# A change to a kernel

A Trainium2 kernel in raw Bass. Each change is traced through the code before it is run; then its result is given, and at the end why.

## The inputs

From the reference program:

~~~python
D_MODEL = 1024
BATCH = 1
SEQ = 256
DEPTH = 2
CHUNK = 64
EPS = 1e-6
N_A = DEPTH // 2
N_B = DEPTH - N_A
A_CHUNK = 128
A_DFF = 2 * D_MODEL
A_GROUPS = 8
A_GROUP_DIM = A_DFF // A_GROUPS
B_HEADS = 16
B_HEAD_DIM = D_MODEL // B_HEADS
N_LEFT_CHUNKS = 8
BAND = (N_LEFT_CHUNKS + 1) * CHUNK
MAX_REL = 256
ATTN_SCALE = B_HEAD_DIM ** -0.5
NEG_INF = -1e30
FFN_HIDDEN = -(-8 * D_MODEL // (3 * 256)) * 256
DEPTH_2 = 1
MEM_LEN = 256
HEAD_DIM = 64
NSA_HEADS = 8
NSA_KV_HEADS = 2
NSA_GROUP = NSA_HEADS // NSA_KV_HEADS
SB_HEADS = 8
MIX_WIDTH = (NSA_HEADS + SB_HEADS) * HEAD_DIM
CMP_LEN = 32
CMP_STRIDE = 16
CMP_HIDDEN = 256
SEL_BLOCK = 64
SEL_TOPK = 16
WINDOW = 512
Q_BLOCK = 128
ROT_DIM = HEAD_DIM // 4
ROPE_THETA = 500000.0
MEM_HEADS = 4
D_FF = 2816
NORM_EPS = 1e-6
NEG = -1e30
FORCE_SCORE = 1e4
KV_W = NSA_KV_HEADS * HEAD_DIM
IN_COLS = sum(IN_SPLITS)
_drawn_inputs = setup_inputs
def setup_inputs(seed=0):
    out = dict(first_inputs(seed))
    for name, value in second_inputs(seed + 1).items():
        if name != "x":
            out[name + "_2"] = value
    return out
def setup_inputs(seed=0):
    import zlib
    import numpy as np
    out = dict(_drawn_inputs(seed))
    spreads = {}
    factors = {'a_sgu_norm': 5.47,
     'kv_norm': 8.0,
     'b_norm': 8.0,
     'b_rel_bias': 5.303,
     'ffn_norm': 2.988,
     'nsa_q_norm_2': 8.0,
     'nsa_kc_norm_2': 8.0,
     'nsa_ks_norm_2': 8.0,
     'nsa_kw_norm_2': 8.0,
     'cmp_pos_k_2': 8.0,
     'cmp_pos_v_2': 3.128,
     'mem_x_norm_2': 8.0,
     'mem_kv_norm_2': 8.0,
     'mem_q_norm_2': 8.0,
     'mem_k_norm_2': 8.0,
     'ffn2_norm_2': 3.257}
    for name, (base, spread) in spreads.items():
        noise = np.random.default_rng([zlib.crc32(name.encode()), seed]).standard_normal(out[name].shape)
        drawn = base * np.exp(spread * noise) if base else spread * noise
        out[name] = __import__('jax').numpy.asarray(drawn.astype(out[name].dtype))
    for name, factor in factors.items():
        out[name] = (out[name] * factor).astype(out[name].dtype)
    return out
~~~

## The kernel

This version passes the check below. Parts that the changes do not touch are left out, as marked.

~~~python
from collections import deque
from contextlib import ExitStack
import concourse.bass as bass
import numpy as np
from concourse import mybir
ACT = mybir.ActivationFunctionType
ALU = mybir.AluOpType
AX = mybir.AxisListType
F32 = mybir.dt.float32
F32R = mybir.dt.float32r
I32 = mybir.dt.int32
D = 1024
# ... lines 13 to 23 left out
class Queues:
# ... lines 25 to 28 left out
    def put(self, eng, fn, after=(), signal=True):
# ... lines 30 to 35 left out
    def pe(self, fn, after=(), signal=False):
        return self.put("pe", fn, after, signal)
    def act(self, fn, after=()):
        return self.put("act", fn, after)
    def dve(self, fn, after=()):
        return self.put("dve", fn, after)
    def pool(self, fn, after=()):
        before = [(self.sem["pool"], self.n["pool"], "pool")] if self.n["pool"] else []
        return self.put("pool", fn, [*after, *before])
    def dma(self, fn, sem, value, after=()):
        self.q["sp"].append((tuple(after), fn, sem, 16))
        return (sem, value, sem.name)
    def now(self):
        return [(self.sem[e], n, e) for e, n in self.n.items() if n]
    def run(self, eng, e):
        seen = {}
        for after, fn, sem, inc in self.q[eng]:
            for s, value, key in after:
                if seen.get(key, 0) < value:
# ... lines 55 to 61 left out
class Weights:
    def __init__(self, Q, raw, raw_sem, half_sem, slots, units):
        self.Q, self.raw, self.raw_sem, self.half_sem, self.units = Q, raw, raw_sem, half_sem, units
        self.free = deque((s, ()) for s in slots)
# ... lines 66 to 74 left out
    def load(self):
# ... lines 76 to 89 left out
        dst = self.raw[r][:, 1024 * half:1024 * half + cols]
        self.loaded[i] = self.Q.dma(lambda e: e.dma_start(dst, ap), sem, value, after)
# ... lines 92 to 94 left out
    def slot(self):
        for f in self.free:
# ... lines 97 to 103 left out
    def begin(self):
# ... lines 105 to 108 left out
        self.free.remove(f)
# ... lines 110 to 113 left out
        t_hi = self.Q.act(lambda e: e.activation(hi[:, 0:cols], raw, ACT.Copy), [self.loaded[i], *last_use])
        self.begun.append((i, f, t_hi))
        return True
    def end(self):
        if not self.begun:
            return
        i, f, t_hi = self.begun.popleft()
        cols = self.units[i][1]
        raw = self.raw_of(i)
        (hi, lo), last_use = f
        t_lo = self.Q.dve(
            lambda e: e.tensor_tensor(lo[:, 0:cols], raw, hi[:, 0:cols].bitcast(F32), ALU.subtract),
            [self.loaded[i], *last_use, t_hi],
        )
        n, half = self.place[i]
        self.raw_read[n % NRAW] += [t_hi, t_lo]
        self.ready.append((hi, lo, (t_hi, t_lo), f[0], cols))
        if i >= HALVES or half:
            self.load()
    def take(self):
        if not self.ready and not self.begun:
            self.begin()
        if not self.ready:
            self.end()
        return self.ready.popleft()
    def release(self, unit, last_use):
        self.free.append((unit[3], (last_use,)))
    def give(self, slot, last_use):
        self.extra = slot
        self.free.append((slot, tuple(last_use)))
    def lend(self):
        slot, last_use = self.free.popleft()
        return slot, last_use
    def withdraw(self):
        f = next(f for f in self.free if f[0] is self.extra)
        self.free.remove(f)
        return list(f[1])
def block(nc, io, out, upto=99):
    ctx = ExitStack()
    sem = lambda name: ctx.enter_context(nc.semaphore(name))
    Q = Queues(sem)
    base = 16512
    K = 1024
# ... lines 157 to 167 left out
    off += 8 * K
    xT = (at("xThi", [128, 8, 256], F32R, off), at("xTlo", [128, 8, 256], F32R, off + 8 * K))
    off += 16 * K
    junk = at("junk", [128, D], F32, off)
    tmp = [at(f"tmp{h}", [128, 4, 128], F32, off + 4 * K + 2 * K * h) for h in range(2)]
    off += 8 * K
    ident = at("ident", [128, 128], F32, off)
    iota_t = at("iota_t", [128, 128], I32, off + 512)
    gains = at("gains", [128, 88], F32, off + 1024)
    stats = at("stats", [128, 608], F32, off + 1376)
    bsp = at("bsp", [128, 8], F32, off + 3808)
    off += 3840
    slot5 = off
    slot(5, off)
    own = off + 16 * K
    END = 229368 - base
    PS = [ctx.enter_context(nc.psum_tensor(f"ps{i}", [128, 512], F32)) for i in range(8)]
# ... lines 185 to 190 stand in the diff
        assert n_stat[0] <= 608
        return stats[:, n_stat[0] - n:n_stat[0]]
    def flat(a):
        return a[:, :, :].rearrange("p a b -> p (a b)")
    def half_of(parts, t):
        return [a[:, :, 128 * t:128 * t + 128] for a in parts]
    t_iota = Q.pool(lambda e: e.iota(iota_t[:, :], [[1, 128]], base=0, channel_multiplier=-1))
    t_ident = Q.pool(lambda e: e.tensor_scalar(ident[:, :], iota_t[:, :], 0.0, None, op0=ALU.is_equal), [t_iota])
    mhalf = stat()
    t_mhalf = Q.pool(lambda e: e.memset(mhalf, -0.5))
    first_use = stat()
    Q.act(lambda e: e.activation(first_use, mhalf, ACT.Gelu), [t_mhalf])
    def load(dst, src, name, after=()):
        s = sem("ld_" + name)
        return Q.dma(lambda e: e.dma_start(dst, src), s, 16, after)
    xin = io["x"].rearrange("(t p) d -> t p d", p=128)
    def load_x(t, h):
# ... lines 208 to 247 left out
    W = Weights(Q, raw, [sem(f"raw{i}") for i in range(NRAW)], [sem(f"raw_half{i}") for i in range(HALVES // 2)], slots[:5], units)
# ... lines 249 to 253 left out
    def mm(ps, w, m, start, stop, after=(), signal=False):
        return Q.pe(lambda e: e.matmul(ps, w, m, start=start, stop=stop), after, signal)
    def three(ps, a, b, start, stop, after=(), signal=False):
        mm(ps, a[0], b[0], start, False, after)
        mm(ps, a[0], b[1], False, False)
        return mm(ps, a[1], b[0], False, stop, signal=signal)
    def transposes(bank, srcs, after):
        tok = None
# ... lines 262 to 271 left out
    def square_sum(src, cols, after):
        ss = stat()
        tok = Q.act(lambda e: e.activation(junk[:, 0:cols], src, ACT.Square, accum_out=ss), [*after, *junk_free])
# ... lines 275 to 285 left out
    def scaled_half(t, h, bank, t_t, g, t_g, parts, free):
        hi, lo = (a[:, 4 * h:4 * h + 4, 128 * t:128 * t + 128] for a in parts)
# ... lines 288 to 293 left out
        ps_free[bank] = [t_m]
        yield
        t_hi = Q.act(lambda e: e.activation(hi, tmp[h][:, :, :], ACT.Copy), [t_m, *free])
        yield
        t_lo = Q.dve(lambda e: e.tensor_tensor(lo, tmp[h][:, :, :], hi.bitcast(F32), ALU.subtract), [t_m, t_hi, *free])
        tmp_free[h] = [t_lo]
        return [t_hi, t_lo]
    def scaled_steps(t, banks, t_t, g, t_g, parts, free):
        halves = [scaled_half(t, h, banks[h], t_t[h], g, t_g, parts, free) for h in range(2)]
        for s in halves:
            next(s)
        ready = []
        for s in halves:
            yield
            next(s)
# ... lines 309 to 313 left out
    def residual_half(t, h, t_d, bank, factor):
        xs = x[t][:, 512 * h:512 * h + 512]
        ps = PS[bank][:, :]
        if factor == 1.0:
            tok = Q.dve(lambda e: e.tensor_tensor(xs, ps, xs, ALU.add), [t_d, t_x[t][h]])
        else:
            tok = Q.dve(lambda e: e.scalar_tensor_tensor(out=xs, in0=ps, scalar=factor, in1=xs, op0=ALU.mult, op1=ALU.add), [t_d, t_x[t][h]])
        ps_free[bank] = [tok]
        t_x[t][h] = tok
    def residual(t, t_d, banks, factor):
        for h in range(2):
            residual_half(t, h, t_d[h], banks[h], factor)
    def project(bank, parts, ready, pair, cols=512, kts=range(8), last=False):
        ps = PS[bank][:, 0:cols]
        n = pair[0][4] // cols
        for kt in kts:
# ... lines 330 to 336 left out
            done_with = last and kt % n == n - 1
            tok = three(ps, [a[:, kt, :] for a in parts], b, kt == 0, kt == 7, after, kt == 7 or done_with)
# ... lines 339 to 341 left out
    def project_T(bank, parts, ready, pair, cols, first, n):
        for i in range(n):
            ps = PS[bank][:, 256 * i:256 * i + 256]
            for kt in range(8):
                u = pair[kt // 4]
                c = cols * (kt % 4) + first + 128 * i
# ... lines 348 to 350 left out
                tok = three(ps, [u[p][:, c:c + 128] for p in range(2)], [a[:, kt, :] for a in parts], kt == 0, kt == 7, after, i == n - 1 and kt == 7)
# ... lines 352 to 354 left out
    def project_steps(bank, parts, ready, pair, cols=512, n=2):
        for kt in range(0, 8, n):
            if kt:
                yield
            tok = project(bank, parts, ready, pair, cols, range(kt, kt + n))
        return tok
    def now(steps):
        while True:
            try:
                next(steps)
            except StopIteration as stop:
                return stop.value
    def ahead(steps, n):
        for _ in range(n):
            next(steps, None)
    def down_bank(h, bank, hT, t_h, us, kts, first, last):
        for i, kt in enumerate(kts):
            u = us[kt // 2]
            b = [u[p][:, D * (kt % 2) + 512 * h:D * (kt % 2) + 512 * h + 512] for p in range(2)]
            after = [*t_h, *(ps_free[bank] if first else ())] if i == 0 else []
            if i == 0 or kt % 2 == 0:
                after += [*u[2]]
            tok = three(PS[bank][:, :], [a[:, kt, :] for a in hT], b, first and i == 0, last and i == len(kts) - 1, after, i == len(kts) - 1)
        return tok
    def down(banks, hT, t_h, us, kts, first, last):
        return [down_bank(h, banks[h], hT, t_h, us, kts, first, last) for h in range(2)]
    def sums_of_x1(banks, hT, t_h, us, kts, first, done_with, at_last=None):
        n = len(kts) // 2
        down_bank(0, banks[0], hT, t_h, us, kts[:n], first, False)
        yield
        toks = [down_bank(0, banks[0], hT, t_h, us, kts[n:], False, True)]
# ... lines 386 to 388 left out
        toks.append(down_bank(1, banks[1], hT, t_h, us, kts, first, True))
        drop(done_with, toks[1])
        return toks
    class End:
        def __init__(self, t_d0, tail, banks, factor, spare=DB[0], long=False):
            self.t_d0, self.tail, self.banks, self.factor, self.spare, self.long = t_d0, tail, banks, factor, spare, long
    def norm_of(t, t_turned):
        return rms(t)
    def enter(end, wants, first, norm=norm_of):
        banks = XB, end.spare
        ready, r = [[], []], [None, None]
        residual(0, end.t_d0, end.banks[0], end.factor)
# ... lines 401 to 406 left out
        else:
# ... lines 408 to 415 left out
            residual(1, t_d, end.banks[1], end.factor)
        r[0] = norm(0, t_t[0][1])
        if end.long:
            first(range(0, 2), *r[0], ready[0][0])
            t_d = now(end.tail)
            residual(1, t_d, end.banks[1], end.factor)
            first(range(2, 4), *r[0], ready[0][0])
        else:
            first(range(0, 4), *r[0], ready[0][0])
        t_t.append(turn_x(1, banks[1]))
        ready[1].append(scaled_xT(1, banks[1], t_t[1], *wants(1)))
        first(range(4, 8), *r[0], ready[0][0])
        r[1] = norm(1, t_t[1][1])
        return [(*r[t], ready[t]) for t in range(2)], banks, t_t
    def split_evac(ps, dst, after, free):
        hi, lo = dst
        t_hi = Q.act(lambda e: e.activation(hi, ps, ACT.Copy), [*after, *free])
        t_lo = Q.dve(lambda e: e.tensor_tensor(lo, ps, hi.bitcast(F32), ALU.subtract), [*after, *free, t_hi])
        return [t_hi, t_lo]
# ... lines 435 to 452 left out
    def gmlp():
# ... lines 454 to 479 left out
        ub_free, ssv, t_v, t_wsp = [[], []], [None, None], [None, None], [None, None]
        def spatial_weights(t):
# ... lines 482 to 484 left out
            t_hi = Q.act(lambda e: e.activation(hi, junk[:, :], ACT.Copy), [t_m])
            t_lo = Q.dve(lambda e: e.tensor_tensor(lo, junk[:, :], hi.bitcast(F32), ALU.subtract), [t_m, t_hi])
            junk_free[:] = [t_lo]
            return [t_hi, t_lo]
        def warm(n):
            for _ in range(n):
                mm(PS[7][:, 0:128], ident[:, :], ident[:, :], True, True, [t_ident])
# ... lines 492 to 505 left out
        pair = [W.take(), W.take()]
        project(GB[0], half_of(xT, 0), ready, pair, 512, range(4))
        t_t = turn_x(1, DB[0])
        pair += [W.take(), W.take()]
        t_p0 = [project(GB[0], half_of(xT, 0), ready, pair, 512, range(4, 8))]
        ready = scaled_xT(1, DB[0], t_t, gain(0), t_gain, xT, [])
        pr.append((*rms(1), ready))
        t_p0.append(project(GB[1], half_of(xT, 1), ready, pair, last=True))
        W.begin()
        for c in range(4):
            if c:
                pair = [W.take(), W.take()]
            if c == 1:
# ... lines 519 to 521 left out
                t_gs.update({i: load_gs(i) for i in range(2)})
            for t in range(2):
                r, t_r, ready = pr[t]
                bank = GB[t]
                t_p = project(bank, half_of(xT, t), ready, pair, last=t) if c else t_p0[t]
# ... lines 527 to 533 left out
                t_hi = Q.act(lambda e, hi=hi, g=g: e.activation(hi, g, ACT.Copy), [t_g])
                ss, t_ss = square_sum(g, 512, [t_g])
                t_lo = Q.dve(lambda e, hi=hi, lo=lo, g=g: e.tensor_tensor(lo, g, hi.bitcast(F32), ALU.subtract), [t_g, t_hi])
                ub_free[t] = [t_lo, t_ss]
# ... lines 538 to 542 left out
                t_v[t] = [t_hi, t_lo]
# ... lines 544 to 553 left out
        def u_project(c, t, pair, t_gs):
            r, t_r, ready = pr[t]
            bank = GB[t]
            t_p = project(bank, half_of(xT, t), ready, pair, last=t)
            for g in range(2):
                vs = [a[:, 512 * c + 256 * g:512 * c + 256 * g + 256] for a in vparts[t]]
                t_sp = three(PS[sp_bank][:, 256 * g:256 * g + 256], [a[:, 2 * c + g, :] for a in wsp[t]], vs, True, True,
                             [*t_v[t], *t_wsp[t], *ps_free[sp_bank]] if g == 0 else (), g == 1)
# ... lines 562 to 564 left out
            t_m = Q.dve(lambda e: e.tensor_tensor(m, PS[sp_bank][:, :], gs[c % 2][:, :], ALU.mult), [t_sp, t_gs, *tmp_free[t]])
# ... lines 566 to 573 left out
        def u_turn(t, t_uv):
            t_t = transposes(turn_bank, [ub[t][:, 128 * i:128 * i + 128] for i in range(4)], [t_uv])
            ub_free[t] = [t_t]
            t_uvT[t] = split_evac(PS[turn_bank][:, :], [flat(a) for a in uvT[t]], [t_t], uvT_free[t])
            ps_free[turn_bank] = t_uvT[t]
        uv, t_d = [None, None], [None, None]
        for c in range(4):
            pair = [W.take(), W.take()]
            _, uv[0] = u_project(c, 0, pair, t_gs[c])
            W.end()
            if c > 0:
                u_turn(1, uv[1])
                dn = [W.take(), W.take()]
                t_d[0] = down(DB[0], uvT[0], t_uvT[0], dn, range(4), c == 1, False)
# ... lines 588 to 595 left out
            if c > 0:
                t_d[1] = down(DB[1], uvT[1], t_uvT[1], dn, range(4), c == 1, False)
# ... lines 598 to 601 left out
        xT_free[:] = [[t_p], [t_p]]
# ... lines 603 to 605 left out
        dn = [W.take(), W.take()]
        t_d0 = down(DB[0], uvT[0], t_uvT[0], dn, range(4), False, True)
        return End(t_d0, sums_of_x1(DB[1], uvT[1], t_uvT[1], dn, range(4), False, dn, W.end), DB, 1.0)
    def ffn(k, end, done, wants, factor, norm=norm_of, hook=None):
# ... lines 610 to 615 left out
        def gated(t, t_p, r, t_r):
            bank = GB[t]
            t_s = Q.act(lambda e: e.activation(sil[t][:, :], PS[bank][:, 0:256], ACT.Silu, scale=r), [t_p, t_r, *sil_free[t]])
            t_h = Q.dve(lambda e: e.scalar_tensor_tensor(out=hid[t][:, :], in0=PS[bank][:, 256:512], scalar=r, in1=sil[t][:, :], op0=ALU.mult, op1=ALU.mult),
# ... lines 620 to 623 left out
        def turn(t):
            t_t = transposes(XB[t], [hid[t][:, 128 * i:128 * i + 128] for i in range(2)], [t_hid[t]])
            hid_free[t] = [t_t]
            t_hT[t] = split_evac(PS[XB[t]][:, 0:256], [flat(a) for a in hT[t]], [t_t], hT_free[t])
            ps_free[XB[t]] = t_hT[t]
        pair = []
        def first(kts, r, t_r, ready):
            if kts[0] % 4 == 0:
                pair.append(W.take())
# ... lines 633 to 635 left out
        pr, _, _ = enter(end, wants, first, norm)
        for c in range(FFN_CHUNKS):
            if c > 0:
                pair = [W.take(), W.take()]
                gated(0, project(GB[0], half_of(xT, 0), pr[0][2][0], pair), *pr[0][:2])
                turn(1)
                dn = [W.take()]
                t_d[0] = down(DB[0], hT[0], t_hT[0], dn, range(2), c == 1, False)
# ... lines 644 to 647 left out
            t_p = project(GB[1], half_of(xT, 1), pr[1][2][0], pair, last=True)
# ... lines 649 to 653 left out
            if c > 0:
                t_d[1] = down(DB[1], hT[1], t_hT[1], dn, range(2), c == 1, False)
# ... lines 656 to 659 left out
        xT_free[:] = [[t_p], [t_p]]
# ... lines 661 to 663 left out
        dn = [W.take()]
        t_d0 = down(DB[0], hT[0], t_hT[0], dn, range(2), False, True)
        return End(t_d0, sums_of_x1(DB[1], hT[1], t_hT[1], dn, range(2), False, dn), DB, factor)
    def attention(end, done, done_own):
# ... lines 668 to 682 left out
        oT = (at("a_oThi", [128, 8, 256], F32R, o), at("a_oTlo", [128, 8, 256], F32R, o + 8 * K))
# ... lines 684 to 691 left out
        def load_bias(g):
            b = bias[g % 2]
            src = bass.AP(tensor=io["rel"].tensor, offset=513 * 4 * g + 129, ap=[[1, 128], [513, 4], [1, 256]])
            t = Q.dma(lambda e: e.dma_start(b[:, :, :], src), sem_b[g % 2], 16 * (g // 2 + 1), [*done, *bias_free[g % 2]])
# ... lines 696 to 698 left out
        def keep_v(g, t, t_p):
            bank = GB[t]
            t_e = Q.act(lambda e: e.activation(V[t][:, 512 * g:512 * g + 512], PS[bank][:, :], ACT.Copy, scale=pr[t][0]), [t_p, pr[t][1], *done])
# ... lines 702 to 705 left out
        def project_kq(g, what, pair, bank):
            dst, free, parts, scale = (kT, kT_free, xT, rb) if what == "k" else (qT, qT_free, qx, rb8)
            ready = [[*a, *b] for a, b in zip(*(p[2][what == "q"] for p in pr))]
            t_p = yield from project_T(bank, parts, ready, pair, 512, 256 * (g % 2), 2)
            d = dst[g % 2]
            t_e = Q.dve(lambda e: e.tensor_tensor(d[:, :, :], PS[bank][:, :].rearrange("p (a b) -> p a b", a=2),
                                                  scale[:, :].unsqueeze(1).to_broadcast([128, 2, 256]), ALU.mult), [t_p, *t_rb, *free[g % 2]])
# ... lines 713 to 718 left out
        def scores(g):
# ... lines 720 to 725 left out
            for i in range(0, 4, 2):
                mx = stat(4)
                for part in range(2):
                    for j in (i, i + 1):
# ... lines 730 to 733 left out
                        tok = mm(PS[bank][:, cols[part][0]], q, k, True, True, [t_kT[g], t_qT[g], *ps_free[bank]] if part == 0 else (), part == 1)
# ... lines 735 to 759 left out
        O_bank = 7
        t_o = {}
        def mix(g, fill):
            t_pt = {}
            def turn(j):
# ... lines 765 to 768 left out
                put = (lambda e: e.activation(flat(d), PS[bank][:, 0:384], ACT.Copy)) if j % 2 else (
                    lambda e: e.tensor_copy(flat(d), PS[bank][:, 0:384]))
                t_pt[j] = (Q.act if j % 2 else Q.dve)(put, [t_t, *PT_free[j % 2]])
                ps_free[bank] = [t_pt[j]]
            def pv(h):
                p = PT[h % 2]
                v = [V[t][:, 256 * g + 64 * h:256 * g + 64 * h + 64] for t in range(2)]
                ps = PS[O_bank][64 * (h % 2):64 * (h % 2) + 64, 256 * (h // 2):256 * (h // 2) + 256]
                mm(ps[:, 0:128], v[0], p[:, 2, :], True, True, [t_pt[h], t_V[0][g // 2], t_V[1][g // 2], *(ps_free[O_bank] if h == 0 else ())])
                mm(ps[:, 128:256], v[0], p[:, 0, :], True, False)
                tok = mm(ps[:, 128:256], v[1], p[:, 1, :], False, True, (), True)
# ... lines 780 to 793 left out
            t_o[g] = split_evac(PS[O_bank][:, :], [a[:, 2 * g:2 * g + 2, :].rearrange("p a b -> p (a b)") for a in oT], [tok], done)
            ps_free[O_bank] = t_o[g]
        def pair_of():
            return [W.take(), W.take()]
        pair_v = pair_of()
        def first(kts, r, t_r, ready):
            first.t_p = project(GB[0], half_of(xT, 0), ready, pair_v, 512, kts)
        W.begin()
        W.begin()
        pr, banks, t_t = enter(end, with_gain(1), first)
# ... lines 804 to 807 left out
        keep_v(0, 0, first.t_p)
# ... lines 809 to 827 left out
        def others():
            pk, pq = pair_k, pair_q
            for g in range(1, 4):
# ... lines 831 to 840 left out
                if g == 3:
                    W.give(slots[5], [t])
                    xT_free[:] = [[t], [t]]
                yield
            for u in range(2):
                for g0, g1 in ((0, 2), (2, 3)):
                    while len(wo) < g1:
                        wo.append(W.take())
                    for h in range(2):
                        for g in range(g0, g1):
                            t = down_bank(h, O_banks[u][h], half_of(oT, u), t_o[g], wo, range(2 * g, 2 * g + 2), g == 0, False)
                            if u and h:
                                W.release(wo[g], t)
                            yield
        wo = []
        O_banks = ((0, 1), (4, 5))
# ... lines 857 to 869 left out
        wo.append(W.take())
        W.pump(2)
        W.begin()
        t_d0 = [down_bank(h, O_banks[0][h], half_of(oT, 0), t_o[3], wo, range(6, 8), False, True) for h in range(2)]
        return End(t_d0, sums_of_x1(O_banks[1], half_of(oT, 1), t_o[3], wo, range(6, 8), False, wo[3:]), O_banks, 1.0, (6, 7))
# ... lines 875 to 953 left out
    def head_rms(a, n, scratch, after, rows=128, scratch_free=()):
# ... lines 955 to 960 left out
    def head_norm(a, n, g, t_g, scratch, after, rows=128, scratch_free=()):
# ... lines 962 to 966 left out
    def rope(a, n, cs, scratch, after, rows=128):
# ... lines 968 to 973 left out
    def gain_rows(dst, name, after):
        return load(dst, io[name].unsqueeze(0).to_broadcast([128, 64]), name, after)
    def mem_keys(done):
        t_g = gain_rows(M.gmk[:, :], "mem_k_norm", done)
        t_gq = gain_rows(M.gmq[:, :], "mem_q_norm", done)
        t_g = Q.pool(lambda e: e.tensor_tensor(M.gmk[:, :], M.gmk[:, :], M.gmq[:, :], ALU.mult), [t_g, t_gq])
# ... lines 980 to 990 left out
        pair = [W.take(), W.take()]
        t_n = []
        for t in range(2):
# ... lines 994 to 996 left out
            t_e = Q.act(lambda e, t=t, r=r, bank=bank: e.activation(M.kv[t][:, :], PS[bank][:, 0:256], ACT.Copy, scale=r), [t_p, t_r, *done])
            M.t_vm = Q.act(lambda e, t=t, r=r, bank=bank: e.activation(M.vm[t][:, :], PS[bank][:, 256:512], ACT.Copy, scale=r), [t_p, t_r, *done])
# ... lines 999 to 1011 left out
    def final_norm(done):
# ... lines 1013 to 1022 left out
        return norm, lambda t: (gg, t_gg, xT, xT_free[t])
    def mixer(end):
# ... lines 1025 to 1033 left out
        oT = (put("oThi", [128, 4, 256], F32R), put("oTlo", [128, 4, 256], F32R))
# ... lines 1035 to 1058 left out
        CA = put("CA", [128, 4, 128])
# ... lines 1060 to 1076 left out
        def pair_of():
            return [W.take(), W.take()]
        t_E1, t_E2, t_G, t_QK = [None] * 2, [None] * 2, [None] * 2, [[], []]
        pair = pair_of()
        def keep(t, dst, cols, t_p):
            bank = GB[t]
            r, t_r, _ = pr[t]
            tok = Q.act(lambda e: e.activation(dst, PS[bank][:, 0:cols], ACT.Copy, scale=r), [t_p, t_r, *done_own])
            ps_free[bank] = [tok]
            return tok
        def first(kts, r, t_r, ready):
            first.t_p = project(GB[0], half_of(xT, 0), ready, pair, 512, kts)
        t_CA = []
        def turn_c(t):
            bank = XB[t]
            twice = tmp[t][:, :, :].rearrange("p a (b d) -> p a b d", b=2)
            t_2 = Q.act(lambda e: e.activation(twice, E1[t][:, 0:256].rearrange("p (a d) -> p a d", a=4).unsqueeze(2).to_broadcast([128, 4, 2, 64]), ACT.Copy),
                        [t_E1[t], *tmp_free[t]])
# ... lines 1095 to 1098 left out
            for par in range(2):
                p = slice(64 * par, 64 * par + 64)
                tok = Q.act(lambda e, p=p, par=par: e.activation(CA[p, :, 64 * t:64 * t + 64], v[p, :, :, par], ACT.Copy), [t_t, *done_own])
            ps_free[bank] = [tok]
            t_CA.append(tok)
        def flat_blocks(kv):
            Ff = junk[:, 0:480].rearrange("p (j c) -> p j c", j=16)
            for h in range(2):
                src = bass.AP(tensor=CA[:, :, :].tensor, offset=CA[:, 2 * kv + h, :].offset, ap=[CA[:, :, :].ap[0], [1, 16], [8, 15]])
                t_f = Q.dve(lambda e, h=h, src=src: e.tensor_tensor(Ff[:, :, 15 * h:15 * h + 15], src, pe_[:, kv, :].unsqueeze(2).to_broadcast([128, 16, 15]), ALU.add),
                            [t_CA[0], t_CA[1], t_pe, *junk_free])
            hi, lo = F[kv]
            t_hi = Q.act(lambda e: e.activation(hi[:, :, :], Ff, ACT.Copy), [t_f, *done_mem])
            t_lo = Q.dve(lambda e: e.tensor_tensor(lo[:, :, :], Ff, hi[:, :, :].bitcast(F32), ALU.subtract), [t_f, t_hi, *done_mem])
            junk_free[:] = [t_lo]
            return [t_hi, t_lo]
# ... lines 1115 to 1126 left out
        def compress_out(kv, t_g, bank):
# ... lines 1128 to 1132 left out
            for i in range(2):
                tok = mm(PS[bank][0:30, 256:320], H1T[:, i, :], w2[:, kv, i, :], i == 0, i == 1, [t_e, t_w2] if i == 0 else (), i == 1)
# ... lines 1135 to 1149 left out
        def norm_qk(t):
# ... lines 1151 to 1153 left out
            junk_free[:] = [next(steps)]
# ... lines 1155 to 1159 left out
        def turn_qk(t):
# ... lines 1161 to 1163 left out
            t_qnT[t] = Q.act(lambda e: e.activation(qnT[:, :, cs], PS[XB[0]][:, :].rearrange("p (a b) -> p a b", a=4), ACT.Copy, scale=0.125), [t_t, *done_own])
            ps_free[XB[0]] = [t_qnT[t]]
            t_t = transposes(XB[1], [a[:, 8 + 2 * i:10 + 2 * i, :].rearrange("p h d -> p (h d)") for i in range(2)], t_QK[t])
            t_KT[t] = Q.act(lambda e: e.activation(KT[:, :, cs], PS[XB[1]][:, 0:256].rearrange("p (a b) -> p a b", a=2), ACT.Copy), [t_t, *done_own])
            ps_free[XB[1]] = [t_KT[t]]
        t_sT = {}
        def project_s(what, i, pair):
            bank = GB[i]
            dst, scale = (sT[0], rb8) if what == "q" else (sT[1], rb)
            ready = [[*a, *b] for a, b in zip(pr[0][2][0], pr[1][2][0])]
            t_p = yield from project_T(bank, xT, ready, pair, 512, 256 * i, 2)
            t_sT[what, i] = Q.dve(lambda e: e.tensor_tensor(dst[:, 2 * i:2 * i + 2, :], PS[bank][:, :].rearrange("p (a b) -> p a b", a=2),
# ... lines 1176 to 1178 left out
        t_SV = [None, None]
        def project_sv(t, pair):
            t_p = project(GB[t], half_of(xT, t), pr[t][2][0], pair)
            t_SV[t] = keep(t, SV[t][:, :], 512, t_p)
            return t_p
        def stick_scores(f, banks):
            zm = ZM[f]
            tok = [None, None]
            for j in range(2):
# ... lines 1188 to 1191 left out
                mm(ps[:, 0:256], k[:, 0:128], q[:, 0:256], True, True, deps)
                tok[j] = mm(ps[:, 256:384], k[:, 128:256], q[:, 128:256], True, True, (), True)
            return tok
        def stick_logs(f, banks, tok, free):
            zm = ZM[f]
            ev = []
            for j in range(2):
                ev.append(Q.dve(lambda e, j=j: e.tensor_tensor(zm[:, j, :], PS[banks[j]][:, 0:384], flat(M.strict), ALU.add), [tok[j], *M.t_const, *free]))
                ps_free[banks[j]] = [ev[-1]]
            z, e_ = flat(zm), flat(L[f])
            return Q.act(lambda e: e.activation(e_, z, ACT.Abs), [*ev, *lent[1]])
        t_L, t_a = [None] * 4, {}
        def stick_softplus(fs, t_a):
            for func, scale, bias in ((ACT.Exp, -1.0, 0.0), (ACT.Ln, 1.0, 1.0)):
                for f in fs:
                    e_ = flat(L[f])
                    t_a[f] = Q.act(lambda e, e_=e_, func=func, scale=scale, bias=bias: e.activation(e_, e_, func, scale=scale, bias=bias), [t_a[f]])
            yield
# ... lines 1210 to 1216 stand in the diff
        def nsa_scores(f, j, turn=None):
            mx, nm, sm, rc = stat(6), stat(6), stat(6), stat(6)
            p = slice(64 * j, 64 * j + 64)
            for n, (cs, bk, ps_, tq, what) in enumerate(pieces):
                q = qnT[p, f, 128 * tq:128 * tq + 128]
                k = kcT[p, 0:30] if what == "c" else KT[p, int(what == "w"), 0:128 * tq + 128]
                tok = mm(PS[S_bank[bk]][:, ps_], q, k, True, True, [*ps_free[S_bank[0]], *ps_free[S_bank[1]], *t_qnT, *t_KT, t_kcT] if n == 0 else (), n == 5)
            if turn:
                nsa_turn(*turn)
            for n, (cs, bk, ps_, tq, what) in enumerate(pieces):
                mask = M.cmask[:, tq, j, :] if what == "c" else M.causal[:, 128 * (1 - tq):256]
                t_a = Q.dve(lambda e, n=n, cs=cs, bk=bk, ps_=ps_, mask=mask: e.tensor_tensor_reduce(
                    SB_[j][:, cs], PS[S_bank[bk]][:, ps_], mask, 1.0, -3.0e38, ALU.add, ALU.max, mx[:, n:n + 1]), [tok, *M.t_const, *sb_free[j]])
            ps_free[S_bank[0]] = ps_free[S_bank[1]] = [t_a]
            t_n = Q.dve(lambda e: e.tensor_scalar(nm, mx, -1.0, 1e29, op0=ALU.mult, op1=ALU.min), [t_a])
            for n, (cs, *_) in enumerate(pieces):
                t_e = Q.act(lambda e, n=n, cs=cs: e.activation(
# ... lines 1234 to 1241 left out
                    tok = Q.dve(lambda e, n=n, cs=cs: e.tensor_scalar(SB_[j][:, cs], SB_[j][:, cs], rc[:, n:n + 1], None, op0=ALU.mult), [t])
                t_w[f, j] = tok
            return weights
        t_pt = [None, None]
        def nsa_turn(f, j):
            b0, b1 = XB
            a = SB_[j]
            t_0 = transposes(b0, [a[:, 128 * i:128 * i + 128] for i in range(4)], [t_w[f, j]])
            t_1 = transposes(b1, [a[:, 512:640], a[:, 640:768]], [t_w[f, j]])
            for i, c in enumerate((768, 800)):
                t_1 = Q.pe(lambda e, i=i, c=c: e.transpose(PS[b1][0:30, 256 + 128 * i:384 + 128 * i], a[:, c:c + 30], ident[:, :]), (), i == 1)
            sb_free[j] = [t_1]
            d = PT[j]
            e0 = Q.act(lambda e: e.activation(d[:, 0:512], PS[b0][:, :], ACT.Copy), [t_0, *PT_free[j]])
            ps_free[b0] = [e0]
            e1 = Q.act(lambda e: e.activation(d[:, 512:768], PS[b1][:, 0:256], ACT.Copy), [t_1, *PT_free[j]])
            e2 = Q.act(lambda e: e.activation(d[0:30, 768:1024], PS[b1][0:30, 256:512], ACT.Copy), [t_1, *PT_free[j]])
# ... lines 1259 to 1281 stand in the diff
                ps, l = PS[C_bank[j]], L[f][:, j, :]
                mm(ps[:, 0:128], M.tri[:, :], l[:, 0:128], True, True, [t_L[f], *M.t_const, *ps_free[C_bank[j]]])
                mm(ps[:, 256:384], M.tri[:, :], l[:, 256:384], True, True)
                mm(ps[:, 128:256], M.tri[:, :], l[:, 128:256], True, False)
                tok[j] = mm(ps[:, 128:256], M.ones[:, :], l[:, 256:384], False, True, (), True)
            for j in range(2):
                t_E = Q.dve(lambda e, j=j: e.tensor_tensor(ZM[f][:, j, :], ZM[f][:, j, :], PS[C_bank[j]][:, 0:384], ALU.subtract), [tok[j]])
                ps_free[C_bank[j]] = [t_E]
            return Q.act(lambda e: e.activation(flat(L[f]), flat(ZM[f]), ACT.Exp), [t_E])
# ... lines 1291 to 1301 stand in the diff
        pr, _, _ = enter(end, with_gain(6), first)
        done_mem = Q.now()
        done_mem += W.withdraw()
        W.end()
        t_rb = rms_rows(rb, rb8, [p[0] for p in pr], [p[1] for p in pr], done_own, (6, 7))
        ahead(t_rb, 1)
        W.end()
        t_E1[0] = keep(0, E1[0][:, :], 512, first.t_p)
        c = [turn_c(0), turn_c(1)]
        next(c[0])
        t_p = project(GB[1], half_of(xT, 1), pr[1][2][0], pair)
        drop(pair, t_p)
        t_E1[1] = keep(1, E1[1][:, :], 512, t_p)
        next(c[1])
        W.pump(2)
        pair = pair_of()
        for t in range(2):
            t_p = project(GB[t], half_of(xT, t), pr[t][2][0], pair)
# ... lines 1320 to 1322 left out
            t_q = Q.act(lambda e, q=q, r=r, bank=GB[t]: e.activation(q, PS[bank][:, :].rearrange("p (k f d) -> p k f d", k=2, f=4), ACT.Copy, scale=r),
                        [t_p, t_r, *done_mem])
            ps_free[GB[t]] = [t_q]
            t_s = Q.act(lambda e, t=t: e.activation(QK[t][:, 8:10, :].rearrange("p h d -> p (h d)"), E1[t][:, 256:384], ACT.Copy), [t_E1[t], *done_mem])
# ... lines 1327 to 1332 left out
        for t in range(2):
            t_p = project(GB[t], half_of(xT, t), pr[t][2][0], pair, 280)
            t_E2[t] = keep(t, E2[t][:, :], 280, t_p)
            if not t:
                W.pump(1)
            t_QK[t].append(Q.act(lambda e, t=t: e.activation(QK[t][:, 10:12, :].rearrange("p h d -> p (h d)"), E2[t][:, 0:128], ACT.Copy), [t_E2[t], *done_mem]))
# ... lines 1339 to 1342 left out
        next(n[0])
        pair = pair_of()
        now(project_s("k", 0, pair))
        next(n[1])
# ... lines 1347 to 1349 left out
        t_g = compress_hidden(0, t_F[0], DB[0][0])
        W.begin()
        pair = [W.take()]
# ... lines 1353 to 1355 left out
        next(kc)
        now(n[0])
        W.end()
        pair.append(W.take())
# ... lines 1360 to 1362 left out
        next(key)
# ... lines 1364 to 1366 left out
        o = next(a for s, a in zip(slots, slot_at) if s is lent[0])
        L = [put(f"L{f}", [128, 2, 384]) for f in range(4)]
# ... lines 1369 to 1383 left out
        next(vc)
# ... lines 1385 to 1388 left out
        t_v = Q.dve(lambda e: e.tensor_copy(vcmp[:, :], vc[0]), [vc[1], *done_own])
        ps_free[XB[0]] = [t_v]
        W.end()
        done_c = Q.now()
        sb_free, PT_free = [done_c, done_c], [done_c, done_c]
        for t in range(2):
            g = G[:, t, :]
            tok = Q.act(lambda e, t=t, g=g: e.activation(g, E2[t][:, 256:280], ACT.Exp, scale=-1.0), [t_E2[t], *done_own])
            tok = Q.dve(lambda e, g=g: e.tensor_scalar(g, g, 1e38, 1.0, op0=ALU.min, op1=ALU.add), [tok])
            t_G[t] = Q.dve(lambda e, g=g: e.reciprocal(g, g), [tok])
        logs = stick_softplus(range(4), t_a)
        next(logs)
        ws = [nsa_scores(0, 0)]
        pair = pair_of()
        project_sv(0, pair)
        ws.append(nsa_scores(0, 1))
        now(logs)
        ws[0]()
        t_p = project_sv(1, pair)
        drop(pair, t_p)
        xT_free[:] = [[t_p], [t_p]]
        oS = [a[:, 4:8, :] for a in xT]
        wo = {}
# ... lines 1412 to 1418 stand in the diff
        def out_bank(*args):
# ... lines 1420 to 1429 stand in the diff
                nsa_turn(f, 0)
                W.begin()
                out_bank(0, 1, range(0, 2), True, False)
                W.end()
            t_A = stick_sums(f)
            nsa_turn(f, 1)
# ... lines 1436 to 1441 stand in the diff
                for h in range(2):
                    out_bank(0, h, [2], False, False)
# ... lines 1444 to 1451 stand in the diff
        def tail():
            for i, fs in enumerate((range(0, 2), range(2, 4))):
                for h in range(2):
                    t = yield from out_steps(1, h, fs, i == 0, i == 1)
                    if i:
                        t_d1.append(t)
                    if h:
                        drop([wo[i], wo[2 + i]], t)
                        if i:
                            W.give(slots[5], [t])
                            xT_free[1] = [t]
                    yield
        xT_free[0] = [t_d0[1]]
        W.pump(1)
        return t_d0, tail(), t_d1
    def to_mem(t_d0, rest, t_d1):
        o = M.fixed
        def put(name, shape, dt=F32):
# ... lines 1470 to 1478 left out
        oT = (put("oThi", [128, 2, 256], F32R), put("oTlo", [128, 2, 256], F32R))
        assert o <= END
        done = Q.now()
        g, t_g, parts, _ = with_gain(7)(0)
        t_q, t_e, r_q, t_w, t_o = ([None, None] for _ in range(5))
        PT_free = [done, done]
        def queries(t, r, t_r, ready):
            bank = 0
            t_p = project(bank, half_of(xT, t), ready, wq, 256)
            xT_free[t] = [t_p]
            t_e[t] = Q.act(lambda e: e.activation(q[t][:, :, :].rearrange("p h d -> p (h d)"), PS[bank][:, 0:256], ACT.Copy, scale=r), [t_p, t_r, *done])
# ... lines 1490 to 1495 left out
        def turn_q(t, bank):
            t_t = transposes(bank, [q[t][:, 2 * i:2 * i + 2, :].rearrange("p h d -> p (h d)") for i in range(2)], [t_e[t]])
            t_q[t] = Q.act(lambda e: e.activation(qT[:, :, 128 * t:128 * t + 128], PS[bank][:, 0:256].rearrange("p (a b) -> p a b", a=2), ACT.Copy, scale=0.125), [t_t, *done])
            ps_free[bank] = [t_q[t]]
        def scores(t, banks):
            mx, nm, sm, rc = stat(4), stat(4), stat(4), stat(4)
            t_s = {}
            for j in range(4):
                p = slice(64 * (j % 2), 64 * (j % 2) + 64)
                bank = banks[j % 2]
                t_s[j % 2] = mm(PS[bank][:, 256 * (j // 2):256 * (j // 2) + 256], qT[p, j // 2, 128 * t:128 * t + 128], M.kmT[p, j // 2, :], True, True,
# ... lines 1507 to 1511 left out
            t_m = Q.dve(lambda e: e.tensor_tensor(nm, mx, r, ALU.mult), [t_m, t_r])
# ... lines 1513 to 1520 left out
            t_w[t] = [Q.dve(lambda e, f=f: e.tensor_tensor(sb[t][:, 2 * f:2 * f + 2, :], sb[t][:, 2 * f:2 * f + 2, :],
                                                           rc[:, 2 * f:2 * f + 2].unsqueeze(2).to_broadcast([128, 2, 256]), ALU.mult), [t_c]) for f in range(2)]
        def turn_p(t, banks):
            t_pt = []
            for f in range(2):
                bank = banks[f]
                t_t = transposes(bank, [sb[t][:, 2 * f + i // 2, 128 * (i % 2):128 * (i % 2) + 128] for i in range(4)], [t_w[t][f]])
                t_pt.append(Q.act(lambda e, f=f, bank=bank: e.activation(flat(PT[f]), PS[bank][:, :], ACT.Copy), [t_t, *PT_free[f]]))
                ps_free[bank] = [t_pt[f]]
            return t_pt
        def mix(t, t_pt, bank):
            for f in range(2):
                for j in range(2):
                    h = 2 * f + j
                    ps = PS[bank][64 * j:64 * j + 64, 128 * f:128 * f + 128]
                    for i in range(2):
                        tok = mm(ps, M.vm[i][:, 64 * h:64 * h + 64], PT[f][:, 2 * j + i, :], i == 0, i == 1,
                                 [t_pt[f], M.t_vm, *(ps_free[bank] if h == 0 else ())] if i == 0 and j == 0 else (), i == 1)
# ... lines 1539 to 1545 stand in the diff
        r = rms(0)
        ahead(rest, 2)
        wq = [W.take()]
        W.begin()
        W.end()
        queries(0, *r, ready)
        ahead(rest, 1)
# ... lines 1553 to 1559 stand in the diff
        halves = []
# ... lines 1561 to 1567 stand in the diff
            next(halves[h])
            if not h:
                next(s[0])
            next(halves[h])
        ready.append(now(halves[1]))
        now(s[0])
        r = rms(1)
        W.begin()
        W.end()
        queries(1, *r, ready)
        t_pt = turn_p(0, XB)
        turn_q(1, 1)
        mix(0, t_pt, DB[0][0])
        wo = [W.take()]
        next(s[1])
        t_d0 = down(XB, half_of(oT, 0), t_o[0], wo, range(2), True, True)
        next(s[1])
        def tail():
            now(s[1])
            yield
            t_pt = turn_p(1, DB[1])
            yield
            mix(1, t_pt, 1)
# ... lines 1591 to 1593 left out
            t_d = down(DB[1], half_of(oT, 1), t_o[1], wo, range(2), True, True)
            drop(wo, t_d[1])
            return t_d
        return End(t_d0, tail(), (XB, DB[1]), 1.0, DB[0], True)
    def with_gain(g):
        return lambda t: (gain(g), t_gain, xT, xT_free[t])
    end = gmlp()
    done = Q.now()
    end = ffn(0, end, done, with_gain(3), 1.0)
    if upto > 1:
        end = attention(end, done, Q.now())
        done = Q.now()
        end = ffn(1, end, done, with_gain(4), 1.0)
    if upto > 2:
        own_memory()
        norm, wants = final_norm(done)
        steps, consts = mem_keys(done), mixer_constants(done)
        def beside(c):
            if c == 0:
                ahead(consts, 1)
            if c == MEM_CHUNK:
                W.pump(2)
            if 1 <= c <= MEM_CHUNK or c == MEM_CHUNK + 2:
                ahead(steps, 1)
            if c == MEM_CHUNK + 4:
                ahead(consts, 1)
# ... lines 1620 to 1626 stand in the diff
    if upto > 4:
        end = to_mem(t_d0, steps, t_d1)
    if upto > 5:
        end = ffn(3, end, Q.now(), with_gain(9), 0.5)
    residual(0, end.t_d0, end.banks[0], end.factor)
    residual(1, now(end.tail) or t_d1, end.banks[1], end.factor)
    oout = out.rearrange("(t p) d -> t p d", p=128)
    fin = []
    for t in range(2):
        for h in range(2):
            cs = slice(512 * h, 512 * h + 512)
            fin.append(Q.dma(lambda e, t=t, cs=cs: e.dma_start(oout[t][:, cs], x[t][:, cs]), sem(f"st{t}{h}"), 16, [t_x[t][h]]))
    Q.q["sp"].append((tuple(fin), None, None, 0))
    with nc.Block() as blk:
        @blk.sync
        def _(e):
            Q.run("sp", e)
        @blk.tensor
# ... lines 1645 to 1709 left out
def kernel(**inputs):
# ... lines 1711 to 1715 left out
    io = {n[3:]: nc.dram_tensor(n, v.shape, _mybir.dt.from_np(v.dtype), kind="ExternalInput").ap() for n, v in arrays.items()}
# ... lines 1717 to 1719 left out
~~~

## The check

Each version is built for the chip and then run in the instruction-level simulator with its race detector on. The run must end, and the outputs must be finite and agree with the reference within bounds. A version can fail by a data race, a semaphore race, a deadlock, NaN or inf, wrong values, a read of memory that it has not written, or a refusal by the build. The simulator fills memory that was never written with NaN and refuses most reads of bytes that still belong to an earlier tile.

## Change 1, to the kernel above

~~~diff
--- before.py
+++ after.py
@@ -185,6 +185,7 @@
     ps_free = [()] * 8
     junk_free, tmp_free, xT_free = [], [[], []], [[], []]
     GB, XB, DB = (0, 1), (2, 3), ((4, 5), (6, 7))
+    MB = ((1, 5), (6, 7))
     n_stat = [0]
     def stat(n=1):
         n_stat[0] += n
@@ -1210,7 +1211,7 @@
             for f in fs:
                 z, e_ = flat(ZM[f]), flat(L[f])
                 t_L[f] = Q.dve(lambda e, z=z, e_=e_: e.scalar_tensor_tensor(out=e_, in0=z, scalar=0.0, in1=e_, op0=ALU.max, op1=ALU.add), [t_a[f]])
-        O_banks, S_bank, C_bank = (0, 1), (4, 5), (6, 7)
+        O_bank, S_bank, C_bank = 0, (4, 5), (6, 7)
         pieces = [(slice(768, 798), 1, slice(256, 286), 0, "c"), (slice(512, 640), 1, slice(0, 128), 0, "s"), (slice(640, 768), 1, slice(128, 256), 0, "w"),
                   (slice(800, 830), 1, slice(288, 318), 1, "c"), (slice(0, 256), 0, slice(0, 256), 1, "s"), (slice(256, 512), 0, slice(256, 512), 1, "w")]
         t_w = {}
@@ -1259,23 +1260,23 @@
             ps_free[b1] = [e2]
             t_pt[j] = [e0, e1, e2]
         t_o = {}
-        def out_of(ps, which, f, tok, free):
-            t_o[which, f] = split_evac(ps, [a[:, f, :] for a in (oT, oS)[which]], [tok], free)
-            ps_free[O_banks[which]] = t_o[which, f]
+        def keep_out(f, tok):
+            for which, parts, free in ((0, oT, done_c), (1, oS, xT_free[0])):
+                t_o[which, f] = split_evac(PS[O_bank][:, 256 * which:256 * which + 256], [a[:, f, :] for a in parts], [tok], free)
+            ps_free[O_bank] = [*t_o[0, f], *t_o[1, f]]
         def nsa_mix(f, t_v):
             for j in range(2):
                 d = PT[j]
                 vs = [E1[t][:, 384 + 64 * j:448 + 64 * j] for t in range(2)]
                 vw = [E2[t][:, 128 + 64 * j:192 + 64 * j] for t in range(2)]
-                ps = PS[O_banks[0]][64 * j:64 * j + 64, 0:256]
+                ps = PS[O_bank][64 * j:64 * j + 64, 0:256]
                 steps = [[(vs[0], d[:, 512:640]), (vw[0], d[:, 640:768]), (vcmp[:, :], d[0:30, 768:896])],
                          [(vs[0], d[:, 0:128]), (vs[1], d[:, 128:256]), (vw[0], d[:, 256:384]), (vw[1], d[:, 384:512]), (vcmp[:, :], d[0:30, 896:1024])]]
                 for t in range(2):
                     for i, (w, m) in enumerate(steps[t]):
                         tok = mm(ps[:, 128 * t:128 * t + 128], w, m, i == 0, i == len(steps[t]) - 1,
-                                 [*t_pt[j], *t_E1, *t_E2, t_v, *ps_free[O_banks[0]]] if t == 0 and i == 0 else (), t == 1 and i == 4)
+                                 [*t_pt[j], *t_E1, *t_E2, t_v, *ps_free[O_bank]] if t == 0 and i == 0 else (), t == 1 and i == 4)
                 PT_free[j] = [tok]
-            out_of(PS[O_banks[0]][:, 0:256], 0, f, tok, done_c)
         def stick_sums(f):
             tok = [None, None]
             for j in range(2):
@@ -1291,11 +1292,10 @@
         def stick_mix(f, t_A):
             for j in range(2):
                 v = [SV[t][:, 64 * (2 * f + j):64 * (2 * f + j) + 64] for t in range(2)]
-                ps, a = PS[O_banks[1]][64 * j:64 * j + 64, 0:256], L[f][:, j, :]
-                mm(ps[:, 0:128], v[0], a[:, 0:128], True, True, [t_A, *t_SV, *ps_free[O_banks[1]]])
+                ps, a = PS[O_bank][64 * j:64 * j + 64, 256:512], L[f][:, j, :]
+                mm(ps[:, 0:128], v[0], a[:, 0:128], True, True, [t_A, *t_SV])
                 mm(ps[:, 128:256], v[0], a[:, 128:256], True, False)
                 tok = mm(ps[:, 128:256], v[1], a[:, 256:384], False, True, (), True)
-            out_of(PS[O_banks[1]][:, 0:256], 1, f, tok, xT_free[0])
             return tok
         W.begin()
         W.begin()
@@ -1412,7 +1412,7 @@
         def out_steps(t, h, fs, first, last):
             for which, parts in ((0, oT), (1, oS)):
                 lhs = [a[:, :, 128 * t:128 * t + 128] for a in parts]
-                tok = down_bank(h, DB[t][h], lhs, t_o[which, fs[-1]], [wo.get(2 * which + i) for i in range(2)], fs, first and which == 0, last and which == 1)
+                tok = down_bank(h, MB[t][h], lhs, t_o[which, fs[-1]], [wo.get(2 * which + i) for i in range(2)], fs, first and which == 0, last and which == 1)
                 if which == 0:
                     yield
             return tok
@@ -1420,10 +1420,6 @@
             return now(out_steps(*args))
         ws[1]()
         for f in range(4):
-            if f == 3:
-                wo.update({i: W.take() for i in (0, 2)})
-                W.end()
-                out_bank(0, 0, range(0, 2), True, False)
             if f < 3:
                 ws = [nsa_scores(f + 1, 0, (f, 0))]
             else:
@@ -1436,6 +1432,10 @@
             W.begin()
             if f < 3:
                 ws[0]()
+                if f == 2:
+                    wo.update({i: W.take() for i in (0, 2)})
+                    early = out_steps(0, 0, range(0, 2), True, False)
+                    next(early)
                 ws.append(nsa_scores(f + 1, 1))
             else:
                 wo.update({i: W.take() for i in (1, 3)})
@@ -1444,8 +1444,11 @@
             W.end()
             if f < 3:
                 ws[1]()
+            if f == 2:
+                now(early)
             nsa_mix(f, t_v)
             tok = stick_mix(f, t_A)
+            keep_out(f, tok)
         W.free.append((lent[0], (tok,)))
         t_d0 = [out_bank(0, h, [3], False, True) for h in range(2)]
         t_d1 = []
@@ -1539,7 +1542,7 @@
                 PT_free[f] = [tok]
             t_o[t] = split_evac(PS[bank][:, 0:256].rearrange("p (a b) -> p a b", a=2), half_of(oT, t), [tok], done)
             ps_free[bank] = t_o[t]
-        residual(0, t_d0, DB[0], 1.0)
+        residual(0, t_d0, MB[0], 1.0)
         ahead(rest, 2)
         t_t = turn_x(0, XB)
         ready = scaled_xT(0, XB, t_t, g, t_g, parts, xT_free[0])
@@ -1553,7 +1556,7 @@
         turn_q(0, 1)
         W.begin()
         ahead(rest, 1)
-        residual_half(1, 0, t_d1[0], DB[1][0], 1.0)
+        residual_half(1, 0, t_d1[0], MB[1][0], 1.0)
         s = [scores(0, XB), scores(1, DB[1])]
         next(s[0])
         ahead(rest, 1)
@@ -1561,7 +1564,7 @@
         for h in range(2):
             if h:
                 ahead(rest, 1)
-                residual_half(1, 1, t_d1[1], DB[1][1], 1.0)
+                residual_half(1, 1, t_d1[1], MB[1][1], 1.0)
                 ready = [now(halves[0])]
             t_t = turn_half(x[1], h, DB[0][h], [t_x[1][h]])
             halves.append(scaled_half(1, h, DB[0][h], t_t, g, t_g, parts, xT_free[1] if h else []))
@@ -1620,7 +1623,7 @@
         end = ffn(2, end, Q.now(), wants, 0.5, norm, beside)
     if upto > 3:
         t_d0, steps, t_d1 = mixer(end)
-        end = End(t_d0, None, DB, 1.0)
+        end = End(t_d0, None, MB, 1.0)
         if upto == 4:
             now(steps)
             end.tail = iter(())
~~~

### Trace

1. Hunks in order.
- `MB = ((1, 5), (6, 7))`: new bank table; `DB` is `((4, 5), (6, 7))`, so only entry [0][0] differs, 4 becomes 1.
- `O_banks` (0, 1) becomes `O_bank` 0.
- `out_of` becomes `keep_out`: two `split_evac` calls out of bank 0, columns 0:256 to `oT`, columns 256:512 to `oS`; `ps_free[0]` holds all four tokens.
- `nsa_mix`: still bank 0, columns 0:256; its evacuation is removed.
- `stick_mix`: bank 0, columns 256:512; the wait on `ps_free` and its evacuation are removed.
- `out_steps`: `DB[t][h]` becomes `MB[t][h]`.
- Loop: the `f == 3` block (two takes, `W.end()`, `out_bank(0, 0, ...)`) is removed; at `f == 2` come two takes and `early` in two halves; `keep_out(f, tok)` follows `stick_mix`.
- `to_mem`: three residuals read `MB`.
- `End(t_d0, None, MB, 1.0)`.

2. The tokens of `keep_out`. `split_evac` queues `t_hi = Q.act(activation(hi, ps, Copy), [*after, *free])` and `t_lo = Q.dve(tensor_tensor(lo, ps, hi, subtract), [*after, *free, t_hi])`. Both read `ps`, which is PSUM. For `f = 0` the loop queues:
- A0: ScalarE reads bank 0, partitions 0 to 127, columns 0:256; waits `tok`, `done_c`.
- D0: VectorE reads the same columns; waits `tok`, `done_c`, A0.
- A1: ScalarE reads bank 0, columns 256:512; waits `tok`, `xT_free[0]`.
- D1: VectorE reads columns 256:512; waits `tok`, `xT_free[0]`, A1.

3. Is A1 ordered against D0? A1's list is `[tok, *xT_free[0]]`. `tok` is the last matmul of `stick_mix`. `xT_free[0]` is `[t_p]` from `project_sv(1, pair)`, a TensorE token that predates the loop. Neither names D0. `Q.act` passes `after` straight to `put`; only `Q.pool` adds a wait of its own. The body of `put` is left out. No ScalarE instruction is queued between A0 and A1 that could wait on a later VectorE count, since the two `split_evac` calls are adjacent. So when A0 completes, D0 is released on VectorE and A1 is next in the ScalarE queue with its waits already met. Both read bank 0 on all four quadrants, 256 columns each. The Trainium skill, PSUM — Partial Sum Buffer, states that two different engines on one bank and quadrant at once raise a collision, a ScalarE read with a VectorE read included, even at disjoint columns. In the old code the halves lay in banks 0 and 1, each with one chain ScalarE then VectorE. The pair D0 and A1 is unordered in bank 0, for every `f` from 0 to 3.

4. Other pairs in `keep_out`. A0 before D0 by `t_hi`; A1 before D1 by `t_hi`; A0 before D1 through A1. D0 against A1 is the only open pair.

5. The wait removed from `stick_mix`. Its first matmul no longer waits on `ps_free`. It is queued directly after `nsa_mix(f)`, whose first matmul waits on `*ps_free[O_bank]`, the four tokens of `keep_out(f - 1)`. The Trainium skill, TensorE: Matmul & The Clock Gate, states that matmuls start and end in program order. That carries the wait to `stick_mix`, and it also lets `tok` cover the `nsa_mix` writes that A0 reads.

6. Accumulation bits in the shared bank. `nsa_mix` with j = 0 finishes group t = 0 (columns 0:128, three matmuls) before group t = 1 starts (columns 128:256, five matmuls), on partitions 0 to 63; j = 1 repeats this on 64 to 127. `stick_mix` then runs `start=True` at 256:384, and a two-matmul group at 384:512. Every group of `nsa_mix` is closed by then, and a start clears bits, not data. The values in columns 0:256 survive until A0 and D0 read them.

7. Bank 1 as `MB[0][0]`. At `f == 2`, `next(early)` runs `down_bank(0, 1, ...)` with `first` true: it waits on `t_o[0, 1]` and `ps_free[1]`. `t_o[0, 1]` was set by `keep_out(1)`, so the key exists; `oT[:, 0]` and `oT[:, 1]` are written by then, with `t_o[0, 0]` earlier on the same two engine queues. `ps_free[1]` is now the token of `keep` in `project_sv(1, pair)`, the last printed reader of `GB[1]`. Between the halves come `nsa_scores(3, 1)` on banks 4 and 5 only. `now(early)` continues with `first and which == 0` false and waits `t_o[1, 1]`. Later use: `stick_sums` banks 6 and 7, `nsa_turn` banks 2 and 3, mixes bank 0. At `f == 3`, `out_bank(0, 1, range(0, 2), True, False)` opens bank 5 after the last scores, as before. `out_bank(0, h, [2], ...)` needs `t_o[which, 2]`, set at the end of trip 2; `[3]` needs trip 3, set before `t_d0`. The open group in bank 1 meets no other writer in the printed lines.

8. Weights. For `fs = range(0, 2)`, `us[kt // 2]` is index 0: `wo[0]` for which 0 and `wo[2]` for which 1, both taken just before. The order of takes stays 0, 2, 1, 3. The removed `W.end()` goes with no data wait, because `take` calls `begin` and `end` itself when nothing is ready. Whether a slot is free at the earlier point is decided in `slot` and `begin`, which are left out. `pair` was dropped after `project_sv(1, ...)`, and the takes move by less than one trip.

9. `to_mem`. `residual(0, t_d0, MB[0], 1.0)` reads banks 1 and 5 after `t_d0` and sets `ps_free[1]`, `ps_free[5]`. `turn_q(0, 1)` writes bank 1 through `transposes`, whose wait list is left out; the neighbouring code sets `ps_free[bank]` after each such call. Bank 0: `queries` calls `project(0, ...)`, and `ps_free[0]` holds the tokens of `keep_out(3)`; the wait lines of `project` are left out. Bank 4 keeps `ps_free[4]` from the last `nsa_scores` until `turn_half(x[1], 0, DB[0][0], ...)`, and no group is open there any more. `MB[1]` equals `DB[1]`, so the two `residual_half` calls read banks 6 and 7 as before.

10. Legality and space. No SBUF is added. D0 and D1 take one PSUM input each; shapes are [128, 256] on both sides; a matmul output at columns 256:512 stays inside the 2 KiB bank. `End(..., MB)` is replaced by `to_mem` when `upto > 4`.

11. Weighing. Steps 5 to 10 close or rest on lines left out that the change leaves alone. Step 3 does not close: the VectorE read of bank 0 columns 0:256 and the ScalarE read of columns 256:512 have no semaphore between them on any schedule, first at `keep_out(0, tok)`, before any of the moved code at `f == 2` runs. The remaining doubt is whether the detector counts two reads at disjoint columns as a conflict. The forecast is a data race in PSUM bank 0.

Verdict before the run: it fails with a data race (chance of passing: 17 in 100).

### Result

The version failed with a data race.

~~~text
PsumBankConflict: PSUM bank conflict (core 0): DVE READ(ps0) and the earlier Activation READ(ps0) both use PSUM bank 0, partitions 0-31, and nothing orders them: the earlier instruction is Activation instruction #514 and engine DVE is only synchronized with Activation instructions through #513.
Prior Instruction I-8445 : ACT Activation out=[dt.float32r@xThi_64_set+1024:[[2048, 128], [1, 256]]] in=[dt.float32@ps0_set+256:[[512, 128], [1, 256]], 0, 1, 0] func=ActivationFunctionType.Copy  update:S[done_act]++1
Current Instruction I-10452 : DVE TensorTensor wait:S[done_act]>=513 out=[dt.float32r@x_oTlo_166_set:[[1024, 128], [1, 256]]] in=[dt.float32@ps0_set:[[512, 128], [1, 256]], dt.float32@x_oThi_165_set:[[1024, 128], [1, 256]]] op=AluOpType.subtract  update:S[done_dve]++1
~~~

## Trying a fix

Step 3 found this. Activation #514, I-8445, is A1 reading `ps0_set+256`; I-10452 is D0 reading `ps0_set`, with VectorE synchronized only through #513, A0's count. The second `split_evac` in `keep_out` must wait for the first one's tokens, which orders A1 after D0.

~~~diff
--- before.py
+++ after.py
@@ -1263,5 +1263,5 @@
         def keep_out(f, tok):
             for which, parts, free in ((0, oT, done_c), (1, oS, xT_free[0])):
-                t_o[which, f] = split_evac(PS[O_bank][:, 256 * which:256 * which + 256], [a[:, f, :] for a in parts], [tok], free)
+                t_o[which, f] = split_evac(PS[O_bank][:, 256 * which:256 * which + 256], [a[:, f, :] for a in parts], [tok, *t_o[0, f]] if which else [tok], free)
             ps_free[O_bank] = [*t_o[0, f], *t_o[1, f]]
         def nsa_mix(f, t_v):
~~~

The four reads become one chain, A0, D0, A1, D1, for every `f`, so no two engines share bank 0. The new wait names an instruction queued earlier, so it adds no cycle, count or space. `nsa_mix` already waits for all four tokens before rewriting the bank. The remaining risk is a fault hidden so far: the earlier weight takes at `f == 2`, whose slot code is left out, or the reuse of bank 1 in `to_mem`. Chance of passing: 86 in 100.

The patched version passed the check.

The run confirms that ordering the two reads which the message names is enough for the check, though not that the patched version is sound on a chip, where it was not run. The patch cures the fault and keeps the shared bank. It gives up the overlap of the first subtract with the second copy. "Must wait for the first one's tokens" is too strong: a first subtract that waits for the second copy closes the pair too.

## Why change 1 failed

The rule that decides the case comes from the Trainium skill, PSUM — Partial Sum Buffer: two engines on one bank and quadrant at once collide, read against read and at disjoint columns included. In the original kernel the halves lay in banks 0 and 1, each with one chain closed by `t_hi`. By that page a chip would be exposed too, with status 1004 and wrong read data when the reads overlap (not run).

The trace in hindsight. The forecast before the run of change 1 was right. Step 3 decided it, and step 11 placed the fault at `keep_out(0, tok)`. The result settles the doubt of step 11: the detector counts two reads at disjoint columns of one bank as a conflict. Steps 3, 8 and 9 rested on left-out lines (`put`; `slot` and `begin`; the waits of `transposes` and `project`). The message bears out step 3's reading of `put`. The patched version alters one line of `keep_out` and passes, so the early weight takes and the reuse of bank 1 raised no second fault in the simulator.

To carry over. When a change merges two PSUM results into one bank, list every read and write of that bank and check that each pair from two different engines that shares a 32-partition quadrant is ordered, by a wait or by a chain of waits. Disjoint columns do not separate them, and a helper that orders only its own two reads is not enough by itself when two of its calls read one bank and quadrant.
